# Two-layer transformer with mixed attention, dense and expert feed-forward, gated embeddings

A Trainium2 kernel in Tile, and a series of changes to it. Each change is traced through the code, then its result is given.

The kernel sends 256 tokens of width 1024 through two layers, each an attention mixer, a feed-forward block (dense in the first layer, eight experts in the second) and a gated per-layer embedding, with a norm closing each of the first two parts. Weights come by DMA into 2048-word chunks of the ring `raw` and of extra rings `post`, `early` and `side`; the scalar engine and a subtracting engine split most of them into high and low float32r parts, and `mm3` adds three matmuls into PSUM tiles of the tags `acc` and `wk`. The first pass over the experts, `experts(0)`, is followed by a conditional second pass, `experts(1)`, which is scheduled as one unit. Near the end of the first pass `closing()` takes the extra rings out of use and prefetches what the last norm and gate read. Data dependencies, slot releases and `tc.issue_after` edges order the engines.

## The inputs

The reference program's inputs, by name, type and shape:

~~~text
x: float32 [1, 256, 1024]
p: float32 [2, 1, 256, 256]
positions: int32 [1, 256]
w_in: float32 [2, 1024, 2956]
w_out: float32 [2, 1024, 1024]
ln_mix_g: float32 [2, 1024]
ln_mix_b: float32 [2, 1024]
diff_lambda: float32 [2, 4, 32]
diff_gain: float32 [2, 64]
nsa_cmp_pos: float32 [2, 2, 32, 64]
nsa_cmp_w1: float32 [2, 2, 2048, 256]
nsa_cmp_w2: float32 [2, 2, 256, 64]
ffn_w1: float32 [1, 1024, 3584]
ffn_w3: float32 [1, 1024, 3584]
ffn_w2: float32 [1, 3584, 1024]
moe_router: float32 [1, 1024, 8]
moe_w1: float32 [1, 8, 1024, 3584]
moe_w3: float32 [1, 8, 1024, 3584]
moe_w2: float32 [1, 8, 3584, 1024]
ln_ffn_g: float32 [2, 1024]
ln_ffn_b: float32 [2, 1024]
ple_proj: float32 [2, 256, 1024]
ple_gate: float32 [2, 1024, 1024]
~~~

## The kernel

This version passes the check below. Parts that the changes do not touch are left out, as marked.

~~~python
import math
from contextlib import ExitStack
import numpy as np
import concourse.bass as bass
import concourse.tile as tile
from concourse import mybir
FT = mybir.dt.float32
FR = mybir.dt.float32r
BF = mybir.dt.bfloat16
I32 = mybir.dt.int32
U32 = mybir.dt.uint32
AF = mybir.ActivationFunctionType
OP = mybir.AluOpType
AX = mybir.AxisListType
S, D, DEPTH = 256, 1024, 2
NT = S // 128
KD = D // 128
N_IN = 2956
D_FF, N_EXP = 3584, 8
NFC = D_FF // 512
PLACES = (128, 128, 128, 128, 128, 64, 32, 32)
STEPS = ((0, 0), (7, 0), (0, 1), (0, 2), (0, 3), (1, 0), (1, 1), (7, 1), (1, 2), (1, 3), (2, 0), (2, 1),
         (5, 0), (5, 1), (2, 2), (2, 3), (3, 0), (3, 1), (6, 0), (3, 2), (3, 3), (4, 0), (4, 1), (4, 2),
         (4, 3), (6, 1))
PLE = 256
ALPHA = (2 * DEPTH) ** 0.25
EPS = 1e-5
NEG = -1e30
NCMP = 15
PI = math.pi
MAGIC = 1.5 * 2.0 ** 23
RAW_BUFS = 4
SIDE_RAW = 3
POST_RAW = 3
EARLY_RAW = 2
AHEAD = 2
SPLIT_BUFS = 5
UNIT = 1024
CHUNK = 2048
# ... lines 40 to 44 left out
def body(ctx, tc, nc, I, out):
    consts = ctx.enter_context(tc.tile_pool(name="consts", bufs=1))
    pers = ctx.enter_context(tc.tile_pool(name="pers", bufs=1))
    wpool = ctx.enter_context(tc.tile_pool(name="wpool", bufs=1))
    psum = ctx.enter_context(tc.tile_pool(name="psum", bufs=1, space=bass.MemoryType.PSUM))
    def ps_tile(shape, tag, bufs):
        return psum.tile(shape, FT, tag=tag, name=tag, bufs=bufs)
    def acc():
        return ps_tile([128, 512], "acc", 4)
    def work():
        return ps_tile([128, 512], "wk", 4)
# ... lines 56 to 58 left out
    def chunk(ring="raw", pool=None, bufs=None):
        if pool is None:
            pool, bufs = rings[ring]
        return pool.tile([128, CHUNK], FT, tag=ring, name=ring, bufs=bufs)
    def load_raw(src, shape):
        names = [n for j in range(4) for n, (_, bufs) in rings.items() if j < bufs]
        turn[0] += 1
        t = chunk(names[turn[0] % len(names)])
        n = int(np.prod(shape[1:]))
        v = t[:, :n].rearrange("p (a b) -> p a b", a=shape[1])
        if src is not None:
            nc.sync.dma_start(v, src)
        return v
    last = {}
    ahead = []
    def split_unit(v, space=None, engine=nc.vector):
        sh = [128] + list(v.shape[1:])
        n = int(np.prod(sh[1:]))
        if space is None:
            hi = wpool.tile([128, UNIT], FR, tag="whi", name="whi", bufs=SPLIT_BUFS)
            lo = wpool.tile([128, UNIT], FR, tag="wlo", name="wlo", bufs=SPLIT_BUFS)
        else:
            hi, lo = (x.bitcast(FR) for x in halves(space()))
        hi = hi[:, :n].rearrange("p (a b) -> p a b", a=sh[1])
        lo = lo[:, :n].rearrange("p (a b) -> p a b", a=sh[1])
        nc.scalar.activation(hi, v, AF.Copy)
        with ExitStack() as order:
            if ahead:
                ahead[0] -= 1
                if ahead[0] < 0:
                    order.enter_context(tc.issue_after(ahead[1].ins))
                if ahead[0] < -4:
                    ahead.clear()
            engine.tensor_sub(lo, v, hi.bitcast(FT))
        return hi, lo
    def words_of(src, shape, brought=()):
        m = UNIT // shape[2]
        r = min(m * (CHUNK // (m * shape[2])), shape[1])
        brought = list(brought)
        for c in range(0, shape[1], r):
            yield brought.pop(0) if brought else load_raw(src[:, c:c + r], [128, r, shape[2]])
    def weights(src, shape, space=None, brought=()):
        m = UNIT // shape[2]
        for raw in words_of(src, shape, brought):
            for u in range(0, raw.shape[1], m):
                wh, wl = split_unit(raw[:, u:u + m], space)
                for j in range(m):
                    yield wh[:, j], wl[:, j]
    def weights_down(wd, c):
        for a in range(2):
            r0 = c * 512 + a * 256
            yield from weights(wd[r0:r0 + 256].rearrange("(p j) n -> p j n", j=2), [128, 2, D])
    def split_sb(hi, lo, src):
        ins = nc.scalar.activation(hi, src, AF.Copy)
        last["lo"] = nc.vector.tensor_sub(lo, src, hi.bitcast(FT))
        return ins
    def mm3(ps, xh, xl, wh, wl, first, last):
        nc.tensor.matmul(ps, xh, wh, start=first, stop=False)
        nc.tensor.matmul(ps, xl, wh, start=False, stop=False)
        return nc.tensor.matmul(ps, xh, wl, start=False, stop=last)
    def distance(rel):
        nc.gpsimd.iota(rel, pattern=[[1, 128]], base=0, channel_multiplier=-1)
        return rel
    rel = distance(chunk()[:, :128].bitcast(I32))
    ident = consts.tile([128, 128], FT, name="ident")
    nc.vector.tensor_scalar(ident, rel, 0.0, None, op0=OP.is_equal)
    h = pers.tile([128, NT, D], FT, name="h")
    def load_x(t):
        nc.sync.dma_start(h[:, t], I["x"][0, t * 128:(t + 1) * 128])
    load_x(0)
    ident_b = consts.tile([128, 128], BF, name="ident_b")
    mask_q = consts.tile([128, 128], BF, name="mask_q")
    mask_k = consts.tile([128, 128], BF, name="mask_k")
    negtri = consts.tile([128, 128], FT, name="negtri")
    negones = consts.tile([128, 128], FT, name="negones")
    before = consts.tile([128, 128], BF, name="before")
    ones_b = consts.tile([128, 128], BF, name="ones_b")
    mask_c = consts.tile([128, NT, 4, NCMP], BF, name="mask_c")
    slots = consts.tile([128, 256], FT, name="slots")
    halfpi = consts.tile([128, 1], FT, name="halfpi")
    one_c = consts.tile([128, 1], FT, name="one_c")
    fold = consts.tile([128, NCMP], FT, name="fold")
    cosB = consts.tile([128, NT, 2, 16], FT, name="cosB")
    sinB = consts.tile([128, NT, 2, 16], FT, name="sinB")
    cosC = consts.tile([128, NT, 2, 32], FT, name="cosC")
    sinC = consts.tile([128, NT, 2, 32], FT, name="sinC")
    epsc = consts.tile([128, 1], FT, name="epsc")
    posT = consts.tile([128, DEPTH, 2, 16], FT, name="posT")
    neglam = consts.tile([128, DEPTH], FT, name="neglam")
    gains = consts.tile([128, DEPTH, 64], FT, name="gains")
    def fill_constants(words):
# ... lines 150 to 196 left out
        PIF = 3.1415925
# ... lines 198 to 224 left out
        for i in range(DEPTH):
            li = 0.8 - 0.6 * math.exp(-0.3 * i)
            nc.vector.tensor_scalar(neglam[:, i:i + 1], neglam[:, i:i + 1], -li, None, op0=OP.add)
            nc.vector.tensor_scalar(gains[:, i], dg[:, i], 1.0 - li, None, op0=OP.mult)
    def turn_tile(src, n, hi, lo, t, k0=0):
        ts = slice(t * 128, (t + 1) * 128)
        for k in range(k0, n, 4):
            m = min(4, n - k)
            p = work().rearrange("p (a b) -> p a b", a=4)[:, :m]
            for j in range(m):
                nc.tensor.transpose(p[:, j], src[:, t, (k + j) * 128:(k + j + 1) * 128], ident)
            ins = split_sb(hi[:, k:k + m, ts], lo[:, k:k + m, ts], p)
        return ins
    def turned(n, tag, pool):
        return [pool.tile([128, n, S], FR, name=tag + c, tag=tag + c) for c in "hl"]
    def x_split(src, n, tag, pool=pers):
        hi, lo = turned(n, tag, pool)
        for t in range(NT):
            turn_tile(src, n, hi, lo, t)
        return hi, lo
    def linear(ps, xT, src, shape, between=None, second=None, head=(), after=None, brought=()):
        K = shape[1]
        parts = list(head)
        n = len(parts)
        for part in weights(src[:, n:], [128, K - n, shape[2]], brought=brought) if n < K else ():
            parts.append(part)
            if second is not None and len(parts) == K // 2:
                second[0]()
        for t in range(NT):
            if t and between is not None:
                between()
            ts = slice(t * 128, (t + 1) * 128)
            with ExitStack() as order:
                if after is not None:
                    order.enter_context(tc.issue_after(last[after].ins))
                for k, (wh, wl) in enumerate(parts):
                    if second is not None and (t, k) == (0, K // 2):
                        with tc.issue_after(ins.ins):
                            second[1]()
                    for f, p in enumerate(ps[t]):
                        fs = slice(f * 512, f * 512 + p.shape[1])
                        ins = mm3(p, xT[0][:, k, ts], xT[1][:, k, ts], wh[:, fs], wl[:, fs],
                                  k == 0, k == K - 1)
            last["linear"] = ins
    def ple_turn(i, pt, ph, pl):
        nc.sync.dma_start(pt, I["p"][i, 0].rearrange("(t p) d -> p t d", p=128))
        for t in range(NT):
            turn_tile(pt, PLE // 128, ph, pl, t)
    def proj_rows(i):
        return I["ple_proj"][i].rearrange("(k p) n -> p k n", p=128)
    def ple_weights(i, space=None):
        return list(weights(proj_rows(i), [128, 2, D], space))
    def ple_project(parts, ph, pl, pp):
        ps = [[acc() for _ in range(2)] for _ in range(NT)]
        for t in range(NT):
            ts = slice(t * 128, (t + 1) * 128)
            for k, (wh, wl) in enumerate(parts):
                for f in range(2):
                    fs = slice(f * 512, (f + 1) * 512)
                    mm3(ps[t][f], ph[:, k, ts], pl[:, k, ts], wh[:, fs], wl[:, fs], k == 0, k == 1)
        def bring():
            for t in range(NT):
                for f in range(2):
                    nc.scalar.activation(pp[:, t, f * 512:(f + 1) * 512], ps[t][f], AF.Copy)
        return bring
    def load_row(name, i, dst):
        nc.sync.dma_start(dst, I[name][i].unsqueeze(0).to_broadcast([128, D]))
        return dst
    def load_gb(name, i, rows):
        return [load_row(f"ln_{name}_{c}", i, r) for c, r in zip("gb", rows)]
    def halves(words):
        return words[:, :D], words[:, D:]
    def rsqrt(y, x, pool):
        n = x.shape[1]
        u = pool.tile([128, n], I32, name="nwu", tag="nwu", bufs=2)
        w = pool.tile([128, n], FT, name="nww", tag="nww", bufs=2)
        nc.vector.tensor_scalar(u, x.bitcast(I32), 1, None, op0=OP.logical_shift_right)
        nc.vector.tensor_scalar(y.bitcast(I32), u, -1.0, float(0x5F3759DF), op0=OP.mult, op1=OP.add)
        for _ in range(3):
            nc.vector.tensor_mul(w, y, y)
            nc.vector.scalar_tensor_tensor(w, w, -0.5, x, op0=OP.mult, op1=OP.mult)
            nc.vector.scalar_tensor_tensor(y, w, 1.5, y, op0=OP.add, op1=OP.mult)
    def table(name, after=None):
        if after is None:
            return tc.keep_in_program_order(nc.scalar.preload_act_table_set(name))
        with tc.issue_after(after.ins):
            return nc.scalar.preload_act_table_set(name)
    class Norm:
        def __init__(self, t, gb, ps, sm, z, sq):
# ... lines 314 to 319 left out
            self.nm = pers.tile([128, 1], FT, name="lnnm", tag="lnnm", bufs=2)
            nc.vector.tensor_scalar(self.nm, self.sm[:, 0:1], self.sm[:, 1:2], -1.0 / D, op0=OP.add, op1=OP.mult)
            self.ss = pers.tile([128, 1], FT, name="lnss", tag="lnss", bufs=2)
            nc.scalar.activation(sq, h[:, t], AF.Square, bias=self.nm, accum_out=self.ss)
        def scale(self):
            zi = nc.vector.scalar_tensor_tensor(self.z, h[:, self.t], self.nm, self.gb[0], op0=OP.add, op1=OP.mult)
            last["sqrt"] = nc.scalar.activation(self.ss, self.ss, AF.Sqrt, bias=epsc, scale=1.0 / D)
            self.rs = pers.tile([128, 1], FT, name="lnrs", tag="lnrs", bufs=2)
            nc.vector.reciprocal(self.rs, self.ss)
            return zi
        def finish(self):
            for f in range(2):
                fs = slice(f * 512, (f + 1) * 512)
                nc.vector.scalar_tensor_tensor(h[:, self.t, fs], self.z[:, fs], self.rs, self.gb[1][:, fs],
                                               op0=OP.mult, op1=OP.add)
    def norm_turn(hT, produce, gb, sm, z, sq, each=None, meanwhile=None):
        if sm is None:
            sm = pers.tile([128, NT, 2], FT, name="lnsm", tag="lnsm", bufs=2)
        n0 = Norm(0, gb, produce and produce(0), sm, z, sq())
        zi = n0.scale()
        if produce is None:
            with tc.issue_after(zi.ins):
                bring = meanwhile()
        n0.finish()
        turn_tile(h, KD, *hT, 0)
        ahead[:] = [AHEAD, last["lo"]]
        if each is not None:
            each(0, hT)
        ps = produce and produce(1)
        if produce is not None:
            bring = meanwhile and meanwhile()
        with tc.issue_after(zi.ins):
            n1 = Norm(1, gb, ps, sm, z, sq())
        n1.scale()
        if bring is not None:
            with tc.issue_after(last["sqrt"].ins):
                bring()
        n1.finish()
        last["turn"] = turn_tile(h, KD, *hT, 1)
        if each is not None:
            each(1, hT)
    def gate_weights(i, f):
        return I["ple_gate"][i].rearrange("(k p) n -> p k n", p=128)[:, :, f * 512:(f + 1) * 512]
    def ple(i, hT, pp, pool, each, brought=()):
        for f in range(2):
            fs = slice(f * 512, (f + 1) * 512)
            ps = [acc() for _ in range(NT)]
            linear([[p] for p in ps], hT, gate_weights(i, f), [128, KD, 512],
                   brought=brought[2 * f:2 * f + 2])
            for t in range(NT):
                sg = pool.tile([128, 512], FT, name="sg", tag="sg", bufs=1)
                last["sigmoid"] = nc.scalar.activation(sg, ps[t], AF.Sigmoid)
                nc.vector.tensor_mul(sg, sg, pp[:, t, fs])
                nc.vector.tensor_add(h[:, t, fs], h[:, t, fs], sg)
                each(t, f)
    class Router:
        def __init__(self, pool):
            rw = pool.tile([128, KD, N_EXP], FT, name="rw")
            nc.sync.dma_start(rw, I["moe_router"][0].rearrange("(k p) e -> p k e", p=128))
            self.w = pool.tile([128, KD, 2, N_EXP], FR, name="rws")
            split_sb(self.w[:, :, 0], self.w[:, :, 1], rw)
            self.ps = []
        def __call__(self, t, hT):
            ts = slice(t * 128, (t + 1) * 128)
            ps = acc()[:2 * N_EXP, :128]
# ... lines 385 to 389 left out
    def mixer(i, hT, second=None):
        if i:
            table("natural_log_exp_and_others", last["sigmoid"])
        with tc.tile_pool(name=f"low{i}", bufs=1, reuse_waits="tile") as lp:
            with tc.tile_pool(name=f"attn{i}", bufs=1, reuse_waits="tile") as ap:
                return mixer_body(i, hT, ap, lp, second)
    def mixer_body(i, hT, ap, lp, second):
        hh, hl = hT
        win = I["w_in"][i].rearrange("(k p) n -> p k n", p=128)
        def project(c0, c1, second=None, head=(), between=None, after=None):
# ... lines 400 to 402 left out
            pj = ap.tile([128, NT, 512], FT, name="pj", tag="pj", bufs=4)
# ... lines 404 to 406 left out
        def rope(dst, src, cs, sn, H, hd):
            half = hd // 2
            sh = [128, NT, H, hd]
            for t in range(NT):
                tmp = ap.tile([128, 512], FT, name="rtmp", tag="rtmp")
# ... lines 412 to 419 left out
        def hv(x, H):
            return x.rearrange("p t (h d) -> p t h d", h=H)
        def qk_transpose(q, k, scale):
            qT = ap.tile([128, 2, S], FT, name="qT", tag="qT", bufs=2)
            kT = lp.tile([128, 2, S], FT, name="kT", tag="kT", bufs=2)
# ... lines 425 to 432 left out
            return qT, kT
        def half(j):
            return slice(64 * j, 64 * j + 64)
        def scores(qT, kT, rows, weigh=()):
            P0 = lp.tile([128, 4, 128], FT, name="P0", tag="P0", bufs=2)
            P1 = lp.tile([128, 4, 256], FT, name="P1", tag="P1", bufs=2)
            mx = ap.tile([128, NT, 4], FT, name="mx", tag="mx", bufs=2)
            den = ap.tile([128, NT, 4], FT, name="den", tag="den", bufs=2)
# ... lines 441 to 470 left out
        def p_transpose(P0, P1):
            PT = lp.tile([128, 1536], FT, name="PT", tag="PT", bufs=2)
# ... lines 473 to 501 left out
        def bc(x):
            return x.unsqueeze(3).to_broadcast([128, NT, 4, 64])
        def turned_block(p):
            return p.rearrange("p (b q) -> p b q", b=2)
        mh, ml = {}, {}
        def finish(g, o):
            mh[g] = ap.tile([128, 2, S], FR, name="mh", tag="mh", bufs=4)
            ml[g] = ap.tile([128, 2, S], FR, name="ml", tag="ml", bufs=4)
            if len(o.shape) == 3:
                split_sb(mh[g], ml[g], o)
                return
            for t in range(NT):
                turn_tile(o.rearrange("p t a d -> p t (a d)"), 2, mh[g], ml[g], t)
        def out_tile():
            return ap.tile([128, NT, 4, 64], FT, name="mo", tag="mo", bufs=1)
# ... lines 517 to 520 left out
        dp = d_ctx.enter_context(tc.tile_pool(name=f"d{i}", bufs=1, side="right", reuse_waits="tile"))
        kr = dp.tile([128, NT, 2, 64], FT, name="kr", tag="kr")
        cmpT = [dp.tile([128, S], FT, name="cmpT", tag="cmpT", bufs=2) for c in range(2)]
        G = [dp.tile([128, 16, 32], FT, name="G", tag="G", bufs=2) for _ in range(2)]
        qr = dp.tile([128, NT, 4, 64], FT, name="qr", tag="ro1", bufs=1)
        dqT = dp.tile([128, 2, S], FT, name="dqT", tag="dqT")
        kcmp = dp.tile([128, 2, NCMP], FT, name="kcmp", tag="kcmp")
# ... lines 528 to 532 left out
        cw2 = dp.tile([128, 2, 2, 2, 64], FT, name="cw2", tag="cw2")
# ... lines 534 to 536 left out
        if i == 0:
            fill_constants(lp.tile([128, 1536], FT, name="words", tag="PT", bufs=2))
        gat = dp.tile([128, NT, 4, 3], FT, name="gat", tag="gat")
# ... lines 540 to 543 left out
        kk = ap.tile([128, NT, 4, 64], FT, name="kk", tag="mo", bufs=1)
# ... lines 545 to 573 left out
        def branch(br):
            return scores(qTD, kTD[:, br:br + 1].to_broadcast([128, 2, S]), half, [gat[:, :, :, 1 + br]])
# ... lines 576 to 587 left out
        for c in range(2):
# ... lines 589 to 596 left out
            hsb = dp.tile([128, 256], FT, name="hsb", tag="cmpT", bufs=2)
# ... lines 598 to 600 left out
        hexp = dp.tile([128, 2, 2, NCMP], FT, name="hexp", tag="hexp")
# ... lines 602 to 604 left out
        hsil = dp.tile([128, 2, 2, NCMP], FT, name="hsil", tag="hsil")
# ... lines 606 to 617 left out
        vcmp = dp.tile([NCMP, 64], FT, name="vcmp", tag="vcmp")
        nc.vector.tensor_copy(vcmp, vcp)
        def meanwhile():
            nonlocal got
            with tc.issue_after(last["linear"].ins):
                values(0, got)
            got = branch(1)
# ... lines 625 to 635 left out
        cm = dp.tile([128, NT, 4], FT, name="cm", tag="cm")
        nc.vector.tensor_reduce(cm, sc, axis=AX.X, op=OP.max)
        nc.vector.tensor_scalar(cm, cm, NEG / 10, None, op0=OP.max)
        pc = dp.tile([128, NT, 4, 32], FT, name="pc", tag="G", bufs=2)
# ... lines 640 to 642 left out
        cd = dp.tile([128, NT, 4], FT, name="cd", tag="cd")
# ... lines 644 to 648 left out
        pcT = lp.tile([NCMP, 4, S], FT, name="pcT", tag="PT", bufs=2)
# ... lines 650 to 659 left out
        aside = side[0].enter_context(tc.tile_pool(name=f"side{i}", bufs=1, side="right", reuse_waits="tile"))
        ro = lp.tile([128, NT, 8, 64], FT, name="ro", tag="ro", bufs=1)
# ... lines 662 to 672 left out
        ro = lp.tile([128, NT, 16, 32], FT, name="ro", tag="ro", bufs=1)
# ... lines 674 to 685 left out
        PT = p_transpose(A0, A1)
        o = pv(PT, lambda t, a: pjk2[:, t, 256 + a * 64:256 + (a + 1) * 64])
        mo = out_tile()
        sq = ap.tile([128, NT, 4, 64], FT, name="otmp", tag="rtmp")
        nc.scalar.activation(sq, o, AF.Square)
        ms = ap.tile([128, NT, 4], FT, name="ms", tag="ms")
        nc.vector.tensor_reduce(ms, sq, axis=AX.X, op=OP.add)
        nc.vector.tensor_scalar(ms, ms, 1.0 / 64, EPS, op0=OP.mult, op1=OP.add)
        mr = ap.tile([128, NT, 4], FT, name="mr", tag="mr")
# ... lines 695 to 716 left out
        sp = lp.tile([128, 1536], FT, name="sp", tag="PT", bufs=2)
        wa = lp.tile([128, 1536], FT, name="wa", tag="PT", bufs=2)
        def parts(x):
            return [turned_block(x[:, j * 512:(j + 1) * 512]) for j in range(2)] + [
                turned_block(x[:, 1024 + j * 256:1024 + (j + 1) * 256]) for j in range(2)]
# ... lines 722 to 740 left out
        if i % 2 == 0:
            pT = [ap.tile([128, PLE // 128, S], FR, name="pT", tag="qT", bufs=2) for _ in range(2)]
            ple_turn(i, ap.tile([128, NT, PLE], FT, name="pt", tag="mo", bufs=1), *pT)
# ... lines 744 to 756 left out
        def row(shape, dt, name):
            return ap.tile(shape, dt, name=name, tag="pj", bufs=4)
        if i % 2:
            rings["side"] = (aside, SIDE_RAW)
        else:
            rings["side"] = (aside, SIDE_RAW - 1)
            pp = aside.tile([128, NT, D], FT, name="pp")
        gb = load_gb("mix", i, [row([128, D], FT, "gb") for _ in range(2)])
        parts = {g: list(weights(wo[:, 2 * g:2 * g + 2], [128, 2, D])) for g in (1, 0)}
        def produce(t):
            ts = slice(t * 128, (t + 1) * 128)
            for g in (1, 0):
                for k, (wh, wl) in enumerate(parts[g]):
                    for f in range(2):
                        fs = slice(f * 512, (f + 1) * 512)
                        mm3(ps[t][f], mh[g][:, k, ts], ml[g][:, k, ts], wh[:, fs], wl[:, fs],
                            False, g == 0 and k == 1)
            return ps[t]
        router = Router(ap) if i % 2 else None
        nT = turned(KD, "hT", pers)
        norm_turn(nT, produce, gb, None, [row([128, D], FT, "lnz") for _ in range(NT)],
                  lambda: ap.tile([128, D], BF, name="lnsq", tag="rtmp"), router,
                  None if i % 2 else lambda: ple_project(ple_weights(i), *pT, pp))
        return nT, router.ps if i % 2 else pp
    def swiglu_dense(hT, late, nT, pool, w1d, w3d, w2d):
        hh, hl = hT
        with tc.tile_pool(name="ffn", bufs=1, reuse_waits="tile") as fp:
            y = [[acc() for _ in range(2)] for _ in range(NT)]
            def up(wd, c, between=None):
                ps = [work() for _ in range(NT)]
                linear([[p] for p in ps], hT,
                       wd.rearrange("(k p) n -> p k n", p=128)[:, :, c * 512:(c + 1) * 512],
                       [128, KD, 512], between=between)
                return ps
            def turn(sl):
                gh = fp.tile([128, 4, S], FR, name="gh", tag="gh", bufs=2)
                gl = fp.tile([128, 4, S], FR, name="gl", tag="gl", bufs=2)
# ... lines 794 to 800 left out
            def down(gT, c):
                parts = list(weights_down(w2d, c))
                def tile(t):
                    ts = slice(t * 128, (t + 1) * 128)
                    for j, (wh, wl) in enumerate(parts):
                        for f in range(2):
                            fs = slice(f * 512, (f + 1) * 512)
                            mm3(y[t][f], gT[0][:, j, ts], gT[1][:, j, ts], wh[:, fs], wl[:, fs],
                                c == 0 and j == 0, c == NFC - 1 and j == 3)
                    return y[t]
                return tile
            sl = gT = None
            def turn_last():
                nonlocal gT
                if sl is not None:
                    gT = turn(sl)
            for c in range(NFC + 1):
                if c == NFC - 1:
                    gb = late()
                if c < NFC:
                    ps = up(w1d, c, turn_last)
                    sl = fp.tile([128, NT, 512], FT, name="sl", tag="sl", bufs=2)
# ... lines 823 to 836 left out
            norm_turn(nT, tile, gb, None, halves(chunk("post")),
                      lambda: pool.tile([128, D], BF, name="lnsq", tag="sg", bufs=1))
    def swiglu_moe(hT, logits, closing):
        hh, hl = hT
        with tc.tile_pool(name="moe", bufs=1, reuse_waits="tile") as mp:
            hsh = mp.tile([128, NT, D], FR, name="hsh")
            hsl = mp.tile([128, NT, D], FR, name="hsl")
            sums = pers.tile([128, NT, 2], FT, name="sums", tag="lnsm", bufs=2)
            quarters = mp.tile([128, NT, 4], FT, name="quarters")
            table("exp_and_others", last["sqrt"])
            lgT = mp.tile([128, D], FT, name="lgT", tag="xs", bufs=1)[:2 * N_EXP, :S]
# ... lines 848 to 852 left out
            lg2 = mp.tile([128, NT, 2, N_EXP], FT, name="lg2")
            nc.vector.tensor_copy(lg2, ps)
            lg = mp.tile([128, NT, N_EXP], FT, name="lg")
            nc.vector.tensor_add(lg, lg2[:, :, 0], lg2[:, :, 1])
            m8 = mp.tile([128, NT, 8], FT, name="m8")
            i8 = mp.tile([128, NT, 8], U32, name="i8")
# ... lines 859 to 861 left out
            fi = mp.tile([128, NT, 2], FT, name="fi")
            nc.vector.tensor_scalar(fi, i8[:, :, 0:2], 1.0, None, op0=OP.add)
            ohe = mp.tile([128, NT, 2, N_EXP], FT, name="ohe")
            nc.vector.tensor_tensor(ohe, slots[:, None, None, :N_EXP].to_broadcast([128, NT, 2, N_EXP]),
                                    fi.unsqueeze(3).to_broadcast([128, NT, 2, N_EXP]), op=OP.is_equal)
            sel = mp.tile([128, NT, N_EXP], BF, name="sel")
# ... lines 868 to 873 left out
            slot = mp.tile([128, NT, N_EXP], FT, name="slot")
# ... lines 875 to 882 left out
            xg_h = pers.tile([128, KD, 256], FR, name="xgh", tag="hTh")
            xg_l = pers.tile([128, KD, 256], FR, name="xgl", tag="hTl")
            gate = mp.tile([128, NT, N_EXP], FT, name="gate")
            slot_r = mp.tile([128, NT, N_EXP], FT, name="slot_r")
            gate_r = mp.tile([128, NT, N_EXP], FT, name="gate_r")
            ids = mp.tile([128, 8], U32, name="ids")
            over = mp.tile([128, 1], I32, name="over")
            expert = [0]
            def gates():
                g2 = mp.tile([128, NT, 2], FT, name="g2")
# ... lines 893 to 899 left out
            def ranks():
                cnt = mp.tile([128, N_EXP], FT, name="cnt")
                nc.vector.tensor_copy(cnt, cps)
                key = mp.tile([128, N_EXP], FT, name="key")
                nc.vector.scalar_tensor_tensor(key, cnt, 8.0, slots[:, :N_EXP], op0=OP.mult, op1=OP.subtract)
                nc.vector.tensor_scalar(key[:, 0:1], key[:, 0:1], 8192.0, None, op0=OP.add)
                top = mp.tile([128, 8], FT, name="top")
                nc.vector.max(top, key)
                nc.vector.max_index(ids, top, key)
                idf = mp.tile([128, 8], FT, name="idf")
                nc.vector.tensor_scalar(idf, ids, 1.0, None, op0=OP.add)
                words = mp.tile([128, 1024], FT, name="words", tag="sl")
# ... lines 912 to 921 left out
                room = mp.tile([128, 8], FT, name="room")
# ... lines 923 to 926 left out
                most = mp.tile([128, 1], FT, name="most")
# ... lines 928 to 936 left out
            def gather(r, n, off, half):
                small = n < 128
                sr, gr = (slot, gate) if r == 0 else (slot_r, gate_r)
                oh = mp.tile([128, NT, 128], FR, name="oh", tag="oh", bufs=1)
# ... lines 941 to 949 left out
                xs = mp.tile([128, D], FT, name="xs", tag="xs", bufs=1)
# ... lines 951 to 957 left out
                if small:
                    x = mp.tile([128, KD, 64], FT, name="xe", tag="xe", bufs=1)[:, :, :n]
# ... lines 960 to 974 left out
                ohT = mp.tile([128, NT, 128], FR, name="ohT", tag="ohT", bufs=3)
# ... lines 976 to 981 left out
                gs = mp.tile([128, 1], FT, name="gs", tag="gs", bufs=3)
                nc.vector.tensor_copy(gs, p[:, 256:257])
                return x, ohT, gs
            class Big:
                cols = [(0, 1024), (1024, 1024), (2048, 1024), (3072, 512)]
                def __init__(self, r, got):
                    self.r, (self.x, self.ohT, self.gs) = r, got
                    self.y = None
                def banks(self, c):
                    return [512] * (self.cols[c][1] // 512)
                def up(self, name, c, between=None):
                    c0, n = self.cols[c]
                    ps = [work() for _ in self.banks(c)]
                    src = of_expert(name, self.r).rearrange("(k p) n -> p k n", p=128)[:, :, c0:c0 + n]
                    for k, (wh, wl) in enumerate(weights(src, [128, KD, n])):
                        if between is not None and k == 4:
                            between()
                        for f, p in enumerate(ps):
                            fs = slice(f * 512, (f + 1) * 512)
                            mm3(p, self.x[0][:, k], self.x[1][:, k], wh[:, fs], wl[:, fs], k == 0, k == KD - 1)
                    return ps
                def turn(self, g, c):
                    gh = mp.tile([128, 8, 128], FR, name="gh", tag="gh")
                    gl = mp.tile([128, 8, 128], FR, name="gl", tag="gl")
# ... lines 1006 to 1012 left out
                def down(self, gT, c):
                    if self.y is None:
                        self.y = [acc() for _ in range(2)]
                    c0, n = self.cols[c]
                    for b in range(n // 512):
                        for j, (wh, wl) in enumerate(weights_down(of_expert("moe_w2", self.r), c0 // 512 + b)):
                            for f in range(2):
                                fs = slice(f * 512, (f + 1) * 512)
                                mm3(self.y[f], gT[0][:, 4 * b + j], gT[1][:, 4 * b + j], wh[:, fs], wl[:, fs],
                                    (c, b, j) == (0, 0, 0), (c, 4 * b + j) == (len(self.cols) - 1, n // 128 - 1))
                def y_split(self, w, ys):
                    yh = mp.tile([128, D], FR, name="yh", tag="gh")
                    yl = mp.tile([128, D], FR, name="yl", tag="gl")
# ... lines 1026 to 1029 left out
                def put_back(self):
                    yh, yl = self.y_split(512, self.y)
                    for f in range(2):
                        fs = slice(f * 512, (f + 1) * 512)
                        for t in range(NT):
                            p = work()
                            nc.tensor.matmul(p, self.ohT[:, t], yh[:, fs], start=True, stop=False)
                            nc.tensor.matmul(p, self.ohT[:, t], yl[:, fs], start=False, stop=True)
                            add_back(t, f, 512, p)
            class Small(Big):
                cols = [(0, 2048), (2048, 1536)]
                def __init__(self, r, got, n):
                    super().__init__(r, got)
                    self.n, self.q = n, 128 // n
                def banks(self, c):
                    w = self.cols[c][1] // self.q
                    return [min(512, w - o) for o in range(0, w, 512)]
                def rows(self, u):
                    return slice(u * self.n, (u + 1) * self.n)
                def up(self, name, c, between=None):
                    c0, n = self.cols[c]
                    ps = [work()[:, :w] for w in self.banks(c)]
                    src = of_expert(name, self.r).rearrange("(k p) n -> p k n", p=128)[:, :, c0:c0 + n]
                    for k in range(KD):
                        raw = load_raw(src[:, k:k + 1], [128, 1, n])
                        if between is not None and k == 4:
                            between()
                        for f, p in enumerate(ps):
                            for u in range(self.q):
                                o = u * (n // self.q) + f * 512
                                nc.tensor.matmul(p[self.rows(u)], self.x[:, k], raw[:, 0, o:o + p.shape[1]],
                                                 start=k == 0, stop=k == KD - 1, skip_group_check=True)
                    return ps
                def turn(self, g, c):
                    w = self.cols[c][1] // self.q
                    gT = mp.tile([128, 8, 128], FT, name="ge", tag="gh")
# ... lines 1066 to 1074 left out
                def down(self, gT, c):
                    if self.y is None:
                        self.y = acc()[:, :D // self.q]
                    c0, n = self.cols[c]
                    w = n // self.q
                    wd = of_expert("moe_w2", self.r)
                    parts = []
                    for u in range(self.q):
                        for a in range(w // 256):
                            r0 = c0 + u * w + a * 256
                            raw = load_raw(wd[r0:r0 + 256].rearrange("(p j) n -> p j n", j=2), [128, 2, D])
                            parts += [(raw[:, j], 2 * a + j, u) for j in range(2)]
                            self.multiply(gT, c, parts)
                        if w % 256 and u % 2:
                            raw = load_raw(None, [128, 2, D])
                            for j in range(2):
                                r0 = c0 + (u + j) * w - 128
                                nc.sync.dma_start(raw[:, j], wd[r0:r0 + 128])
                            parts += [(raw[:, j], w // 128 - 1, u - 1 + j) for j in range(2)]
                            self.multiply(gT, c, parts)
# ... lines 1095 to 1103 left out
                def put_back(self):
                    w = D // self.q
                    yh, yl = self.y_split(w, [self.y])
                    for f in range(self.q):
                        rs = self.rows(f)
                        for t0 in range(0, NT, 512 // w):
                            p = work().rearrange("p (t n) -> p t n", n=w)
                            for t in range(t0, t0 + 512 // w):
                                nc.tensor.matmul(p[:, t - t0], self.ohT[rs, t], yh[rs, :w], start=True, stop=False)
                                nc.tensor.matmul(p[:, t - t0], self.ohT[rs, t], yl[rs, :w], start=False, stop=True)
                            for t in range(t0, t0 + 512 // w):
                                add_back(t, f, w, p[:, t - t0])
                    if w < 512:
                        nc.vector.tensor_add(sums, quarters[:, :, :2], quarters[:, :, 2:])
            def add_back(t, f, w, p):
                fs = slice(f * w, (f + 1) * w)
                nc.vector.scalar_tensor_tensor(h[:, t, fs], h[:, t, fs], 1.0, p, op0=OP.mult, op1=OP.add,
                                               accum_out=(sums if w == 512 else quarters)[:, t, f:f + 1])
            def experts(base):
                with ExitStack() as order:
                    experts_in(base, order)
            def experts_in(base, order):
                places = [128] * N_EXP if base else PLACES
                seq = STEPS if base == 0 else [(r, c) for r in range(N_EXP) for c in range(len(Big.cols))]
                first = {}
                for s, (r, c) in enumerate(seq):
                    first.setdefault(r, s)
                halves_ = [0]
                made = {}
                def make(r):
                    n = places[r]
                    got = gather(r, n, PLACES[r] if base else 0, halves_[0])
                    if n == 128:
                        halves_[0] ^= 1
# ... lines 1138 to 1145 left out
                if base == 0:
                    order.enter_context(tc.issue_after(done["oh"].ins))
                    order.enter_context(tc.issue_after(done["hs"].ins))
                if base == 0:
                    for t in range(NT):
                        nc.vector.tensor_scalar(h[:, t], h[:, t], ALPHA, None, op0=OP.mult)
                before_ = g = gT = None
                def turn_last():
                    nonlocal gT
                    if g is not None:
                        gT = before_[0].turn(g, before_[1])
                def finish_last():
                    ex, c = before_
                    if c == len(ex.cols) - 1:
                        ex.put_back()
                for s, (r, c) in enumerate(seq):
                    now = made[r]
                    if s == 3 and base == 0:
                        flag.append(nc.values_load(over[0:1, 0:1], min_val=0, max_val=1))
                    ps = now.up("moe_w1", c, turn_last)
                    sl = mp.tile([128, 1024], FT, name="sl", tag="sl")
                    for f, p in enumerate(ps):
                        nc.scalar.activation(sl[:, f * 512:f * 512 + p.shape[1]], p, AF.Silu)
                    if before_ is not None:
                        before_[0].down(gT, before_[1])
                    elif s == 0:
                        make_for(s)
                    ps = now.up("moe_w3", c)
                    for f, p in enumerate(ps):
                        fs = slice(f * 512, f * 512 + p.shape[1])
                        nc.vector.scalar_tensor_tensor(sl[:, fs], sl[:, fs], now.gs, p, op0=OP.mult, op1=OP.mult)
                    if before_ is not None:
                        make_for(s)
                        finish_last()
                    g, before_ = sl, (now, c)
                    if s == 0 and base == 0:
                        turn_last()
                        now.down(gT, c)
# ... lines 1184 to 1186 left out
                if base == 0:
                    closing()
                finish_last()
            flag = []
            experts(0)
            with tc.If(flag[0] > 0):
                experts(1)
            return sums
    hT = turned(KD, "hT", pers)
    table("natural_log_exp_and_others")
    turned_0 = turn_tile(h, KD, *hT, 0)
    second = (lambda: load_x(1), lambda: turn_tile(h, KD, *hT, 1))
    for i in range(DEPTH):
        hT, got = mixer(i, hT, None if i else second)
        with tc.tile_pool(name=f"post{i}", bufs=1, reuse_waits="tile") as pool:
            rings["post"] = (pool, POST_RAW)
            if i % 2 == 0:
                nT = turned(KD, "hG", pool)
                table("silu_and_others", last["sqrt"])
                pp = got
                swiglu_dense(hT, lambda: load_gb("ffn", i, halves(chunk("post"))), nT, pool, I["ffn_w1"][i // 2],
                             I["ffn_w3"][i // 2], I["ffn_w2"][i // 2])
            else:
                rings["early"] = (pool, EARLY_RAW)
                own = [(n,) + rings[n] for n in ("early", "post", "side") for _ in range(2)]
                kept = {}
                def held():
                    return chunk(*own.pop(0))
                def held_raw(src, shape):
                    v = held().rearrange("p (a b) -> p a b", a=shape[1])
                    nc.sync.dma_start(v, src)
                    return v
                def closing():
                    for n in ("early", "post", "side"):
                        del rings[n]
                    n = PLE // 128 * S
                    words = held()
                    kept["p"] = [words[:, j * n:(j + 1) * n].rearrange("p (k s) -> p k s", s=S).bitcast(FR)
                                 for j in range(2)]
                    ple_turn(i, pool.tile([128, NT, PLE], FT, name="pt", tag="sg", bufs=1), *kept["p"])
                    kept["raw"] = held_raw(proj_rows(i), [128, 2, D])
                    kept["gb"] = load_gb("ffn", i, halves(held()))
                    kept["proj"] = [[half.bitcast(FR) for half in halves(held())] for _ in range(2)]
                    kept["gate"] = [held_raw(gate_weights(i, 0)[:, :4], [128, 4, 512])]
                def projected():
                    for j, (hi, lo) in enumerate(kept["proj"]):
                        nc.scalar.activation(hi, kept["raw"][:, j], AF.Copy)
                        nc.vector.tensor_sub(lo, kept["raw"][:, j], hi.bitcast(FT))
                    return ple_project(kept["proj"], *kept["p"], pp)
                sm = swiglu_moe(hT, got, closing)
            with tc.tile_pool(name=f"gate{i}", bufs=1, reuse_waits="tile") as gp:
                if i % 2:
                    nT = turned(KD, "hG", gp)
                    scratch = pers.tile([128, 1], FT, name="lnss", tag="lnss", bufs=2)
                    nc.scalar.activation(scratch, sm[:, 0, 0:1], AF.Sqrt, bias=epsc, scale=0.0)
                    kept["gate"] += [load_raw(gate_weights(i, f)[:, k:k + 4], [128, 4, 512])
                                     for f, k in ((0, 4), (1, 0))]
                    pp = chunk().rearrange("p (t d) -> p t d", t=NT)
                    norm_turn(nT, None, kept["gb"], sm, halves(chunk()),
                              lambda: pool.tile([128, D], BF, name="lnsq", tag="sg", bufs=1),
                              meanwhile=projected)
                table("sigmoid_and_others", last["sqrt"])
                gT = nT
                if i + 1 < DEPTH:
                    hT = turned(KD, "hT", pers)
                    each = lambda t, f: turn_tile(h, 4 * f + 4, *hT, t, 4 * f)
                else:
                    each = lambda t, f: nc.sync.dma_start(
                        out[0, t * 128:(t + 1) * 128, f * 512:(f + 1) * 512], h[:, t, f * 512:(f + 1) * 512])
                ple(i, gT, pp, pool, each, kept["gate"] if i % 2 else ())
            rings.pop("post", None)
    side[0].close()
_INS = ["x", "p", "positions", "w_in", "w_out", "ln_mix_g", "ln_mix_b", "diff_lambda", "diff_gain",
        "nsa_cmp_pos", "nsa_cmp_w1", "nsa_cmp_w2", "ffn_w1", "ffn_w3", "ffn_w2", "moe_router",
        "moe_w1", "moe_w3", "moe_w2", "ln_ffn_g", "ln_ffn_b", "ple_proj", "ple_gate"]
def kernel(**inputs):
    import concourse.bacc as _bacc
# ... lines 1264 to 1269 left out
    for name, a in arrays.items():
        feeds[f"in_{name}_dram"] = a
        aps[name] = nc.dram_tensor(f"in_{name}_dram", a.shape, mybir.dt.from_np(a.dtype),
                                   kind="ExternalInput").ap()
    out = nc.dram_tensor("out_0_dram", (1, S, D), FT, kind="ExternalOutput").ap()
# ... lines 1275 to 1279 left out
~~~

## The check

Each version is built for the chip and then run in the instruction-level simulator with its race detector on. The run must end, and the outputs must be finite and agree with the reference within bounds. A version can fail by a data race (a PSUM bank conflict among them), a semaphore race, a deadlock, NaN or inf, wrong values, a read of memory that it has not written, or a refusal by the build. The simulator fills memory that was never written with NaN and refuses most reads of bytes that still belong to an earlier tile. Tile gives a tile its slot at its first write; tiles of one tag take their slots in the order in which the code first writes them, while other ready work may be reordered; a deadlock over slots is found when the kernel is built.

## Change 1, to the kernel above

~~~diff
--- before.py
+++ after.py
@@ -1115,10 +1115,11 @@
                                 add_back(t, f, w, p[:, t - t0])
                     if w < 512:
                         nc.vector.tensor_add(sums, quarters[:, :, :2], quarters[:, :, 2:])
+            added = []
             def add_back(t, f, w, p):
                 fs = slice(f * w, (f + 1) * w)
-                nc.vector.scalar_tensor_tensor(h[:, t, fs], h[:, t, fs], 1.0, p, op0=OP.mult, op1=OP.add,
-                                               accum_out=(sums if w == 512 else quarters)[:, t, f:f + 1])
+                added[:] = [nc.vector.scalar_tensor_tensor(h[:, t, fs], h[:, t, fs], 1.0, p, op0=OP.mult, op1=OP.add,
+                                               accum_out=(sums if w == 512 else quarters)[:, t, f:f + 1])]
             def experts(base):
                 with ExitStack() as order:
                     experts_in(base, order)
@@ -1187,6 +1188,8 @@
                 if base == 0:
                     closing()
                 finish_last()
+                if base == 0:
+                    last["back"] = added[0]
             flag = []
             experts(0)
             with tc.If(flag[0] > 0):
@@ -1212,10 +1215,6 @@
                 kept = {}
                 def held():
                     return chunk(*own.pop(0))
-                def held_raw(src, shape):
-                    v = held().rearrange("p (a b) -> p a b", a=shape[1])
-                    nc.sync.dma_start(v, src)
-                    return v
                 def closing():
                     for n in ("early", "post", "side"):
                         del rings[n]
@@ -1224,10 +1223,11 @@
                     kept["p"] = [words[:, j * n:(j + 1) * n].rearrange("p (k s) -> p k s", s=S).bitcast(FR)
                                  for j in range(2)]
                     ple_turn(i, pool.tile([128, NT, PLE], FT, name="pt", tag="sg", bufs=1), *kept["p"])
-                    kept["raw"] = held_raw(proj_rows(i), [128, 2, D])
+                    kept["raw"] = next(words_of(proj_rows(i), [128, 2, D]))
                     kept["gb"] = load_gb("ffn", i, halves(held()))
                     kept["proj"] = [[half.bitcast(FR) for half in halves(held())] for _ in range(2)]
-                    kept["gate"] = [held_raw(gate_weights(i, 0)[:, :4], [128, 4, 512])]
+                    kept["gate"] = [load_raw(gate_weights(i, f)[:, k:k + 4], [128, 4, 512])
+                                    for f, k in ((0, 0), (0, 4), (1, 0))]
                 def projected():
                     for j, (hi, lo) in enumerate(kept["proj"]):
                         nc.scalar.activation(hi, kept["raw"][:, j], AF.Copy)
@@ -1239,8 +1239,6 @@
                     nT = turned(KD, "hG", gp)
                     scratch = pers.tile([128, 1], FT, name="lnss", tag="lnss", bufs=2)
                     nc.scalar.activation(scratch, sm[:, 0, 0:1], AF.Sqrt, bias=epsc, scale=0.0)
-                    kept["gate"] += [load_raw(gate_weights(i, f)[:, k:k + 4], [128, 4, 512])
-                                     for f, k in ((0, 4), (1, 0))]
                     pp = chunk().rearrange("p (t d) -> p t d", t=NT)
                     norm_turn(nT, None, kept["gb"], sm, halves(chunk()),
                               lambda: pool.tile([128, D], BF, name="lnsq", tag="sg", bufs=1),
~~~

The change loads `kept["raw"]` and all three `kept["gate"]` pieces in `closing()` through `load_raw`, and records the last `add_back` instruction in `last["back"]`. Two things are to be checked: whether `z` and `pp` can each get a `raw` slot without waiting on reads ordered after their first writes, and whether `experts(1)` can get `raw` slots while the tiles loaded in `closing()` are unread.

`z` is first written by `zi` in `n0.scale()`, and `pp` by `bring`, after the second norm's `last["sqrt"]`. The `tensor_sub` pair in `projected` that ends the use of `kept["raw"]` stands under `tc.issue_after(zi.ins)`. The first gate piece is read by two splits in `ple`, and with `AHEAD = 2` neither gets an edge. So that piece can free a slot for `z`, and `kept["raw"]` then one for `pp`; no circle starts here.

`closing()` deletes `early`, `post` and `side`, so its four `load_raw` tiles fill the `RAW_BUFS = 4` slots of `raw`. Next in the code, `experts(1)` has only 128-row places, and `Big.up` loads through `weights`: a fifth `raw` tile, inside the conditional unit. `kept["raw"]` is freed only behind `zi`, which reads `h`, and the unit writes `h` in `add_back`. The gate pieces are freed by splits into `whi` and `wlo`, whose tiles follow the unit's own under those tags. The unit waits for slots of `raw`, and all four wait for the unit. `last["back"]` has no printed reader.

Verdict: it deadlocks.

Result: the version deadlocked.

~~~text
DeadlockException: Deadlock detected!
Tile raw_11663 (needed by I-11621, BassTileConditionalBlock from kernel.py::1195) is waiting for a slot of tag 'raw' (without tag= or offset=, a tile's tag is its name) of pool 'wpool' (bufs=4); all of that tag's slots are held by raw_11575, raw_11582, raw_11584, raw_11586.
If the tiles on a line above must be live at the same time, raise bufs= for their tag or give some of them another tag.
  line 1273, in kernel: with tile.TileContext(nc) as tc:
~~~

## Change 2, to the kernel above

~~~diff
--- before.py
+++ after.py
@@ -335,11 +335,10 @@
     def norm_turn(hT, produce, gb, sm, z, sq, each=None, meanwhile=None):
         if sm is None:
             sm = pers.tile([128, NT, 2], FT, name="lnsm", tag="lnsm", bufs=2)
+        if produce is None:
+            bring = meanwhile()
         n0 = Norm(0, gb, produce and produce(0), sm, z, sq())
         zi = n0.scale()
-        if produce is None:
-            with tc.issue_after(zi.ins):
-                bring = meanwhile()
         n0.finish()
         turn_tile(h, KD, *hT, 0)
         ahead[:] = [AHEAD, last["lo"]]
~~~

The change calls `meanwhile()` at the start of `norm_turn` when `produce` is None, before `Norm(0, ...)` and outside `tc.issue_after(zi.ins)`. Two things are to be checked: whether the four `acc()` tiles of `ple_project` can get their banks at this earlier point, and whether the `raw` ring can still serve `z` and then `pp`, which `bring` first writes after the second norm's `last["sqrt"]`.

`ple_project` takes 2 × `NT` = 4 tiles from `acc()`, a tag with 4 buffers. Each tile is 512 fp32 words, one bank; the Trainium skill ("PSUM — Partial Sum Buffer") gives 8 banks per partition, which `acc` and `wk` share four and four. The experts' `self.y` tiles are read in `put_back`, traced before `swiglu_moe` returns. After the four, the next `acc()` stands in `ple`, behind `bring`, which reads them all; `turn_tile` uses `work()`. `projected` reads `kept["raw"]` and `kept["p"]` and fills `kept["proj"]`, all from `held()`, so it needs nothing of the norm. The banks come free.

The `raw` tiles after the experts are, by first write, two gate loads, `z`, `pp`: four tiles for `RAW_BUFS = 4`. `zi` takes the third slot, the second `last["sqrt"]` needs no `pp`, and `bring` takes the fourth. One further load, the last four rows of `f` = 1, follows `pp`; `z`, whose last reader `n1.finish()` does not need that load, frees a slot for it.

Verdict: it passes the check.

Result: the version passed the check.

## Change 3, to the kernel above

~~~diff
--- before.py
+++ after.py
@@ -1239,8 +1239,6 @@
                     nT = turned(KD, "hG", gp)
                     scratch = pers.tile([128, 1], FT, name="lnss", tag="lnss", bufs=2)
                     nc.scalar.activation(scratch, sm[:, 0, 0:1], AF.Sqrt, bias=epsc, scale=0.0)
-                    kept["gate"] += [load_raw(gate_weights(i, f)[:, k:k + 4], [128, 4, 512])
-                                     for f, k in ((0, 4), (1, 0))]
                     pp = chunk().rearrange("p (t d) -> p t d", t=NT)
                     norm_turn(nT, None, kept["gb"], sm, halves(chunk()),
                               lambda: pool.tile([128, D], BF, name="lnsq", tag="sg", bufs=1),
~~~

The change removes the two `load_raw` calls that appended to `kept["gate"]` before the last `norm_turn`, so `ple` receives one brought piece. Two things are to be checked: whether `words_of` loads exactly the remaining row blocks of `gate_weights` for both values of `f`, and whether the `raw` ring has slots for those later loads while `pp` is still held.

`ple` slices `brought[2 * f:2 * f + 2]`, so `f` = 0 gets the one held piece and `f` = 1 an empty list. In `words_of` the shape is [128, 8, 512]: `m` is 1024 / 512 = 2, `r` is min(2 · 2, 8) = 4, and `c` takes 0 and 4. For `f` = 0 the pop returns `gate_weights(i, 0)[:, :4]`, and the step at 4 loads rows 4 to 7. For `f` = 1 both steps load. All eight row blocks reach `linear` in order for each `f`.

In `raw`, the first writes after the experts are `z`, then `pp` in `bring`, then these three loads. With `RAW_BUFS = 4`, two loads fit beside `z` and `pp`. The third takes the slot that `z` leaves after `n1.finish()`, which depends on no gate weight, so `pp` may stay until its last `tensor_mul`. One `linear` holds 8 parts in 4 split units, within `SPLIT_BUFS = 5`, so its matmuls can start and release them for the next `f`.

Verdict: it passes the check.

Result: the version passed the check.

## Change 4, to the kernel above

This one passes the check and is taken as given; a later change starts from it.

~~~diff
--- before.py
+++ after.py
@@ -1115,10 +1115,11 @@
                                 add_back(t, f, w, p[:, t - t0])
                     if w < 512:
                         nc.vector.tensor_add(sums, quarters[:, :, :2], quarters[:, :, 2:])
+            added = []
             def add_back(t, f, w, p):
                 fs = slice(f * w, (f + 1) * w)
-                nc.vector.scalar_tensor_tensor(h[:, t, fs], h[:, t, fs], 1.0, p, op0=OP.mult, op1=OP.add,
-                                               accum_out=(sums if w == 512 else quarters)[:, t, f:f + 1])
+                added[:] = [nc.vector.scalar_tensor_tensor(h[:, t, fs], h[:, t, fs], 1.0, p, op0=OP.mult, op1=OP.add,
+                                               accum_out=(sums if w == 512 else quarters)[:, t, f:f + 1])]
             def experts(base):
                 with ExitStack() as order:
                     experts_in(base, order)
~~~

## Change 5, on top of change 3

~~~diff
--- before.py
+++ after.py
@@ -1212,10 +1212,6 @@
                 kept = {}
                 def held():
                     return chunk(*own.pop(0))
-                def held_raw(src, shape):
-                    v = held().rearrange("p (a b) -> p a b", a=shape[1])
-                    nc.sync.dma_start(v, src)
-                    return v
                 def closing():
                     for n in ("early", "post", "side"):
                         del rings[n]
@@ -1224,10 +1220,11 @@
                     kept["p"] = [words[:, j * n:(j + 1) * n].rearrange("p (k s) -> p k s", s=S).bitcast(FR)
                                  for j in range(2)]
                     ple_turn(i, pool.tile([128, NT, PLE], FT, name="pt", tag="sg", bufs=1), *kept["p"])
-                    kept["raw"] = held_raw(proj_rows(i), [128, 2, D])
+                    kept["raw"] = next(words_of(proj_rows(i), [128, 2, D]))
                     kept["gb"] = load_gb("ffn", i, halves(held()))
                     kept["proj"] = [[half.bitcast(FR) for half in halves(held())] for _ in range(2)]
-                    kept["gate"] = [held_raw(gate_weights(i, 0)[:, :4], [128, 4, 512])]
+                    kept["gate"] = [load_raw(gate_weights(i, f)[:, k:k + 4], [128, 4, 512])
+                                    for f, k in ((0, 0), (0, 4), (1, 0))]
                 def projected():
                     for j, (hi, lo) in enumerate(kept["proj"]):
                         nc.scalar.activation(hi, kept["raw"][:, j], AF.Copy)
@@ -1239,8 +1236,8 @@
                     nT = turned(KD, "hG", gp)
                     scratch = pers.tile([128, 1], FT, name="lnss", tag="lnss", bufs=2)
                     nc.scalar.activation(scratch, sm[:, 0, 0:1], AF.Sqrt, bias=epsc, scale=0.0)
-                    pp = chunk().rearrange("p (t d) -> p t d", t=NT)
-                    norm_turn(nT, None, kept["gb"], sm, halves(chunk()),
+                    pp = held().rearrange("p (t d) -> p t d", t=NT)
+                    norm_turn(nT, None, kept["gb"], sm, halves(held()),
                               lambda: pool.tile([128, D], BF, name="lnsq", tag="sg", bufs=1),
                               meanwhile=projected)
                 table("sigmoid_and_others", last["sqrt"])
~~~

The change loads `kept["raw"]` and three `kept["gate"]` pieces through `load_raw` in `closing()`, and takes `pp` and the norm's `z` from `held()`. Two things are to be checked: whether the six entries of `own` suffice for every `held()` call up to `z`, and whether `experts(1)` under `tc.If` can get `raw` slots while the tiles loaded in `closing()` await their readers.

`own` has six entries: two each of `early`, `post` and `side`. `closing()` now calls `held()` for `words`, for `gb` and twice for `kept["proj"]`, four in all, which leaves the two `side` entries to `pp` and `z`. `side` has `SIDE_RAW` = 3 slots in this layer and is deleted from `rings`, so no later load enters it. This place holds.

`closing()` also makes four `load_raw` tiles, `kept["raw"]` and three gate pieces; with the other rings deleted they occupy all `RAW_BUFS = 4` slots of `raw`. Then comes `experts(1)`, one conditional unit, whose `Big.up` needs a `raw` tile through `weights` and `load_raw`. To free `kept["raw"]`, the `tensor_sub` pair in `projected` must issue; it stands behind `zi`, and `zi` reads `h`, which the unit's `add_back` writes. To free a gate piece, `ple` must split it into `whi` and `wlo` tiles, which come after the unit's tiles of those tags. Zero slots are open, and each of the four holders waits for the unit that wants `raw` slots: a deadlock.

Verdict: it deadlocks.

Result: the version deadlocked.

~~~text
DeadlockException: Deadlock detected!
Tile raw_11663 (needed by I-11621, BassTileConditionalBlock from kernel.py::1192) is waiting for a slot of tag 'raw' (without tag= or offset=, a tile's tag is its name) of pool 'wpool' (bufs=4); all of that tag's slots are held by raw_11575, raw_11582, raw_11584, raw_11586.
If the tiles on a line above must be live at the same time, raise bufs= for their tag or give some of them another tag.
  line 1270, in kernel: with tile.TileContext(nc) as tc:
~~~

## Change 6, on top of change 4

~~~diff
--- before.py
+++ after.py
@@ -1213,10 +1213,6 @@
                 kept = {}
                 def held():
                     return chunk(*own.pop(0))
-                def held_raw(src, shape):
-                    v = held().rearrange("p (a b) -> p a b", a=shape[1])
-                    nc.sync.dma_start(v, src)
-                    return v
                 def closing():
                     for n in ("early", "post", "side"):
                         del rings[n]
@@ -1225,10 +1221,11 @@
                     kept["p"] = [words[:, j * n:(j + 1) * n].rearrange("p (k s) -> p k s", s=S).bitcast(FR)
                                  for j in range(2)]
                     ple_turn(i, pool.tile([128, NT, PLE], FT, name="pt", tag="sg", bufs=1), *kept["p"])
-                    kept["raw"] = held_raw(proj_rows(i), [128, 2, D])
+                    kept["raw"] = next(words_of(proj_rows(i), [128, 2, D]))
                     kept["gb"] = load_gb("ffn", i, halves(held()))
                     kept["proj"] = [[half.bitcast(FR) for half in halves(held())] for _ in range(2)]
-                    kept["gate"] = [held_raw(gate_weights(i, 0)[:, :4], [128, 4, 512])]
+                    kept["gate"] = [load_raw(gate_weights(i, f)[:, k:k + 4], [128, 4, 512])
+                                    for f, k in ((0, 0), (0, 4), (1, 0))]
                 def projected():
                     for j, (hi, lo) in enumerate(kept["proj"]):
                         nc.scalar.activation(hi, kept["raw"][:, j], AF.Copy)
@@ -1240,8 +1237,6 @@
                     nT = turned(KD, "hG", gp)
                     scratch = pers.tile([128, 1], FT, name="lnss", tag="lnss", bufs=2)
                     nc.scalar.activation(scratch, sm[:, 0, 0:1], AF.Sqrt, bias=epsc, scale=0.0)
-                    kept["gate"] += [load_raw(gate_weights(i, f)[:, k:k + 4], [128, 4, 512])
-                                     for f, k in ((0, 4), (1, 0))]
                     pp = chunk().rearrange("p (t d) -> p t d", t=NT)
                     norm_turn(nT, None, kept["gb"], sm, halves(chunk()),
                               lambda: pool.tile([128, D], BF, name="lnsq", tag="sg", bufs=1),
~~~

The change replaces `held_raw` with `load_raw` and `words_of` in `closing()`, which now loads `kept["raw"]` and all three `kept["gate"]` pieces there. Two things are to be checked: whether the loads of `experts(1)` can get `raw` slots before those tiles are read, and whether the first write of `z` gets a `raw` slot that does not depend on `projected`, whose `tensor_sub` pair is issued after `zi`.

`closing()` first deletes `early`, `post` and `side`, then calls `load_raw` four times: once inside `words_of` for `kept["raw"]`, three times for `kept["gate"]`. The ring `raw` has `RAW_BUFS = 4` slots, so none is left. `experts(1)` follows as one conditional unit, and its `Big.up` wants a further `raw` tile. `kept["raw"]` is last read by the `tensor_sub` pair in `projected`, placed behind `zi`; `zi` reads `h`, which `add_back` writes in the unit. The gate pieces are read only by the splits in `ple`, whose `whi` and `wlo` tiles are first written after the unit's. All four releases wait for the unit, and the unit waits for a release: the circle is closed.

`z` is written by `zi`, later than the unit's tiles in the `raw` order, so the block above is met first. By itself `z` would not need `projected`: the first gate piece is read by two splits, and `AHEAD = 2` leaves both without an edge. The version deadlocks at the conditional.

Verdict: it deadlocks.

Result: the version deadlocked.

~~~text
DeadlockException: Deadlock detected!
Tile raw_11663 (needed by I-11621, BassTileConditionalBlock from kernel.py::1193) is waiting for a slot of tag 'raw' (without tag= or offset=, a tile's tag is its name) of pool 'wpool' (bufs=4); all of that tag's slots are held by raw_11575, raw_11582, raw_11584, raw_11586.
If the tiles on a line above must be live at the same time, raise bufs= for their tag or give some of them another tag.
  line 1271, in kernel: with tile.TileContext(nc) as tc:
~~~
